# Two transformer layers with mixed attention, gated feed-forward and adaptive modulation

A Trainium2 kernel in Tile, and a series of changes to it. Each change is traced through the code, then its result is given.

`run` walks a list of groups; each streams a weight matrix in blocks by DMA into `raw` tiles, splits every half block into an F32R `hi` part on ScalarE and a `lo` remainder on VectorE, and multiplies on TensorE with three products per pair. A group accumulates in up to six PSUM banks drawn from eight slots of tag `"b"`. Its `done` or `after` hook reads the banks at the end, either at once or through steps queued with `later`. Attention, pooling and the queued steps are generators in `self.sides`, and `tick` advances each of them once between half blocks; spare VectorE time goes to `ada_side`. Tile supplies semaphores and slots, and `tc.manual_schedule()` keeps the emitted order on each engine.

## The kernel

This version passes the check below. Parts that the changes do not touch are left out, as marked.

~~~python
import numpy as np
import concourse.bass as bass
import concourse.tile as tile
from concourse import mybir
F32 = mybir.dt.float32
F32R = mybir.dt.float32r
AF = mybir.ActivationFunctionType
ALU = mybir.AluOpType
AX = mybir.AxisListType
D = 2048
T = 256
DFF1 = 5632
DFF2 = 8192
EPS = 1e-6
NEG = -1e30
VEC = {}
_n = 0
for _name, _w in (("pre_mix", 16), ("pre_ffn", 16), ("n_attn", 16), ("n_mlp", 16), ("g_swa", 8), ("g_fox", 8),
                  ("p_scale", 8), ("c", 32), ("b_ada", 96), ("conv", 352)):
    VEC[_name] = (_n, _n + _w)
    _n += _w
NVEC = _n
class Meter:
    def __init__(self, engine, cost):
        self.engine, self.cost, self.work = engine, cost, 0.0
    def __getattr__(self, name):
        f = getattr(self.engine, name)
        def call(*args, **kw):
            out = kw["out"] if "out" in kw else args[0]
            n = 1
            for w in out.shape[1:]:
                n *= w
            self.work += self.cost(name, n, args)
            return f(*args, **kw)
        return call
def pe_cost(name, n, args):
# ... lines 37 to 40 left out
    k, m = args[1].shape[0], args[1].shape[-1]
    return max(n / 600, 0.11) / (2 if m <= 64 else 1)
def dve_cost(name, n, args):
    return 0.06 + n / (1920 if name in ("tensor_scalar", "tensor_copy") else 960)
class Group:
    def __init__(self, name, nk, width, load, banks, xs, conv=None, before=None, prep=None, after=None, side=None, done=None):
        self.name, self.nk, self.width, self.load, self.banks, self.xs = name, nk, width, load, banks, xs
        self.conv, self.before, self.prep, self.after, self.side, self.done = conv, before, prep, after, side, done
        self.kpc = max(1, 1024 // width)
        self.nb = nk // (2 * self.kpc)
def a_banks(nf, col0=0):
    return [[("A", 256 * j, col0 + 128 * (i + j)) for j in range(min(2, nf - i))] for i in range(0, nf, 2)]
def b_banks(widths, col0=0):
    out = []
    for tt in range(2):
        c = col0
        for n in widths:
            out.append([("B", 0, n, tt, c)])
            c += n
    return out
class Kernel:
    def __init__(self, tc, a, out, es):
        self.tc, self.nc, self.a, self.out = tc, tc.nc, a, out
        self.pe = Meter(tc.nc.tensor, pe_cost)
        self.dve = Meter(tc.nc.vector, dve_cost)
        self.spare = 0.0
        self.fill = None
        P = lambda n, b, **k: es.enter_context(tc.tile_pool(name=n, bufs=b, **k))
        self.ps = P("ps", 8, space=bass.MemoryType.PSUM)
        self.cst = P("cst", 1)
        self.gen = None
        self.raw_p = P("raw", 4)
        self.w_p = P("w", 4)
        self.a8_p = P("a8", 8)
        self.p4_p = P("p4", 9)
        self.row_p = P("row", 1)
        self.p2_p = P("p2", 6)
        self.sm_p = P("sm", 8)
        self.sides = []
        self.n = 0
    def bank(self, tag="aux"):
        self.n += 1
        return self.ps.tile([128, 512], F32, tag="b", name=f"b{self.n}_{tag}")
    def A8(self, shape, dt=F32):
        self.n += 1
        return self.a8_p.tile(shape, dt, tag="a8", name=f"a8_{self.n}")
    def P4(self, shape, dt=F32):
        self.n += 1
        return self.p4_p.tile(shape, dt, tag="p4", name=f"p4_{self.n}")
    def P2(self, w, dt=F32):
        self.n += 1
        return self.p2_p.tile([128, w], dt, tag="p2", name=f"p2_{self.n}")
    def sm(self, w):
        self.n += 1
        return self.sm_p.tile([128, w], F32, tag="sm", name=f"sm_{self.n}")
    def const(self, name, shape, dt=F32):
        return self.cst.tile(shape, dt, tag=name, name=name)
    def vec(self, name, i, n=1):
        o = VEC[name][0] + i
        return self.vecs[:, o:o + n]
    def run(self, groups):
        nc = self.nc
        blocks = [(g, b) for g in groups for b in range(g.nb)]
        raws, ws = {}, {}
        dma_p = [0]
        conv_p = [0]
        def dma_to(i):
            while dma_p[0] <= min(i, len(blocks) - 1):
                g, b = blocks[dma_p[0]]
                self.n += 1
                t = self.raw_p.tile([128, 2080], F32, tag="raw", name=f"raw{self.n}")
                g.load(t[:, :2 * g.kpc * g.width].rearrange("p (k f) -> p k f", f=g.width), b)
                raws[dma_p[0]] = t
                dma_p[0] += 1
        def conv_to(j):
            while conv_p[0] <= min(j, 2 * len(blocks) - 1):
                i, u = divmod(conv_p[0], 2)
                dma_to(i + 2)
                g, b = blocks[i]
                w = g.kpc * g.width
                self.n += 1
                hi = self.w_p.tile([128, 1040], F32R, tag="hi", name=f"hi{self.n}")[:, :w]
                lo = self.w_p.tile([128, 1040], F32R, tag="lo", name=f"lo{self.n}")[:, :w]
                raw = raws[i][:, u * w:(u + 1) * w]
                views = g.conv or (lambda d, r: [(d, r)])
                for h, r in views(hi, raw):
                    nc.scalar.copy(h, r)
                for (l, r), (h, _) in zip(views(lo, raw), views(hi, raw)):
                    self.dve.tensor_tensor(out=l, in0=r, in1=h.bitcast(F32), op=ALU.subtract)
                ws[conv_p[0]] = (hi, lo)
                if u:
                    raws.pop(i)
                conv_p[0] += 1
        banks = None
        for i, (g, b) in enumerate(blocks):
            last = b == g.nb - 1
            conv_to(2 * i + 3)
            if b == 0:
                if g.before:
                    g.before()
                if g.side:
                    self.sides += g.side()
                banks = None
            if g.prep:
                g.prep(b)
            if banks is None:
                banks = [self.bank(g.name) for _ in g.banks]
            w2 = [ws.pop(2 * i), ws.pop(2 * i + 1)]
            def unit(bank, prog, u):
                for kk in range(g.kpc):
                    k = (2 * b + u) * g.kpc + kk
                    w = [t[:, kk * g.width:(kk + 1) * g.width] for t in w2[u]]
                    self.products(bank, prog, w, g.xs(k), k == 0, k == g.nk - 1)
            nb = len(banks)
            if not last:
                for u in range(2):
                    if u:
                        conv_to(2 * i + 4)
                    for bank, prog in zip(banks, g.banks):
                        unit(bank, prog, u)
                    self.tick()
                continue
            for n, (bank, prog) in enumerate(zip(banks, g.banks)):
                unit(bank, prog, 0)
                unit(bank, prog, 1)
                if n == (nb - 1) // 2 and nb > 1:
                    self.tick()
                if g.done:
                    g.done(n, bank)
            self.tick()
            if g.after:
                g.after(banks)
    def products(self, bank, prog, w, x, first, last):
        nc = self.nc
        (wh, wl), (xh, xl) = w, x
        for n, op in enumerate(prog):
            passes = ((wh, xh), (wh, xl), (wl, xh))
            for m, (ww, xx) in enumerate(passes):
                if op[0] == "A":
                    _, o, c = op
                    dst, lhsT, rhs = bank[:, o:o + 256], ww[:, c:c + 128], xx
                else:
                    _, o, w_, tt, c = op
                    dst, lhsT, rhs = bank[:, o:o + w_], xx[:, 128 * tt:128 * tt + 128], ww[:, c:c + w_]
                self.pe.matmul(dst, lhsT, rhs, start=first and n == 0 and m == 0,
                                 stop=last and n == len(prog) - 1 and m == 2, skip_group_check=True)
    def tick(self):
        for s in list(self.sides):
            if next(s, "end") == "end":
                self.sides.remove(s)
        spare = 0.95 * self.pe.work - self.dve.work
        self.spare = min(self.spare + spare - getattr(self, "last_spare", spare), 4.0)
        self.last_spare = spare
        while self.fill and self.spare >= 1.3:
            before = self.dve.work
            if next(self.fill, "end") == "end":
                self.fill = None
            self.spare -= self.dve.work - before
            self.last_spare -= self.dve.work - before
    def later(self, *steps, every=1):
        def gen():
            for f in steps:
                for _ in range(every):
                    yield
                f()
        self.sides.append(gen())
    def drain(self, gen):
        if gen in self.sides:
# ... lines 209 to 211 left out
    def loader(self, w, k0, c0, n):
        def load(t, b):
            rows = 128 * t.shape[1]
            r = k0 + rows * b
            self.nc.sync.dma_start(out=t, in_=w[r:r + rows, c0:c0 + n].rearrange("(k p) f -> p k f", p=128))
        return load
    def make_ht(self, src, gain, shift=None):
        nc = self.nc
        his = [self.A8([128, 8, 256], F32R) for _ in range(2)]
        los = [self.A8([128, 8, 256], F32R) for _ in range(2)]
        done = [0]
        def emit(i):
            bk = self.bank()
            for f in range(2):
                for tt in range(2):
                    self.pe.transpose(bk[:, 256 * f + 128 * tt:256 * f + 128 * tt + 128], src(tt, 2 * i + f), self.ident)
            h = his[i // 4][:, 2 * i % 8:2 * i % 8 + 2]
            l = los[i // 4][:, 2 * i % 8:2 * i % 8 + 2]
            if shift is None:
# ... lines 231 to 246 left out
        def need(n):
            while done[0] < min(n, 8):
                emit(done[0])
                done[0] += 1
        def xs(k):
            return his[k // 8][:, k % 8], los[k // 8][:, k % 8]
# ... lines 253 to 263 left out
    def square_sum(self, src, acc, w=512):
        j = self.P2(512)
        self.nc.scalar.activation(j[:, :w], src, AF.Square, accum_out=acc)
# ... lines 267 to 278 left out
    def attn1(self, jobs, v_of, evac, bias, sink):
        nc = self.nc
        n = len(jobs)
        S, Z, DEN, PT = {}, {}, {}, {}
# ... lines 283 to 294 left out
        def soft(i):
            h = jobs[i][3]
            s = S.pop(i)
            z = self.P2(512)
            st = self.sm(8)
            if sink:
                nc.gpsimd.tensor_copy(out=z[:, 0:386:385], in_=self.sink8[:, h:h + 1].to_broadcast([128, 2]))
                self.dve.scalar_tensor_tensor(out=z[:, 1:385], in0=self.distm, scalar=-8.0 * 2.0 ** (-8.0 * (h + 1) / 16),
                                               in1=s[:, 0:384], op0=ALU.mult, op1=ALU.add)
                r0, r1 = slice(0, 129), slice(129, 386)
            else:
                for o, w, tt in ((0, 128, 0), (128, 256, 1)):
                    self.dve.scalar_tensor_tensor(out=z[:, 1 + o:1 + o + w], in0=s[:, o:o + w],
                                                   scalar=self.c8[:, 16 * tt + h:16 * tt + h + 1],
                                                   in1=self.foxm[:, o:o + w], op0=ALU.add, op1=ALU.add)
                r0, r1 = slice(1, 129), slice(129, 385)
            self.dve.tensor_reduce(out=st[:, 0:1], in_=z[:, r0], axis=AX.X, op=ALU.max, negate=True)
            self.dve.tensor_reduce(out=st[:, 1:2], in_=z[:, r1], axis=AX.X, op=ALU.max, negate=True)
            self.dve.tensor_scalar(out=st[:, 2:4], in0=st[:, 0:2], scalar1=0.125, scalar2=None, op0=ALU.mult)
            nc.scalar.activation(z[:, r0], z[:, r0], AF.Exp, bias=st[:, 2:3], scale=0.125, accum_out=st[:, 4:5])
            nc.scalar.activation(z[:, r1], z[:, r1], AF.Exp, bias=st[:, 3:4], scale=0.125, accum_out=st[:, 5:6])
            Z[i], DEN[i] = z, st
        def norm(i):
            z, st = Z[i], DEN.pop(i)
            self.dve.reciprocal(out=st[:, 6:8], in_=st[:, 4:6])
            self.dve.tensor_scalar(out=z[:, 1:129], in0=z[:, 1:129], scalar1=st[:, 6:7], scalar2=None, op0=ALU.mult)
            self.dve.tensor_scalar(out=z[:, 129:385], in0=z[:, 129:385], scalar1=st[:, 7:8], scalar2=None, op0=ALU.mult)
        def trans(i):
            z = Z.pop(i)
            t = self.bank()
            for m in range(3):
                self.pe.transpose(t[:, 128 * m:128 * m + 128], z[:, 1 + 128 * m:129 + 128 * m], self.ident)
            pt = self.P2(512)
            nc.scalar.copy(pt[:, :384], t[:, :384])
            PT[i] = pt
        def pv(i):
            o = self.bank()
            for kt in range(2):
                for e in (i - 1, i):
                    half, h = jobs[e][2], jobs[e][3]
                    p = slice(64 * half, 64 * half + 64)
                    if kt == 0:
                        self.pe.matmul(o[p, 0:256], v_of(h, 0), PT[e][:, 0:256], start=True, stop=False,
                                         skip_group_check=True)
                    else:
                        self.pe.matmul(o[p, 128:256], v_of(h, 1), PT[e][:, 256:384], start=False, stop=True,
                                         skip_group_check=True)
            PT.pop(i - 1)
            PT.pop(i)
            evac(i // 2, o)
        for i in range(n + 3):
            if i < n:
                qk(i)
            if 0 <= i - 2 < n:
                trans(i - 2)
            if 0 <= i - 3 < n and (i - 3) % 2:
                pv(i - 3)
            if i < n:
                soft(i)
            if 0 <= i - 1 < n:
                norm(i - 1)
            yield
    def o_evac(self, his, los, gain, acc, base=0):
        nc = self.nc
        def evac(i, o):
            k = base + i
            g = gain[:, k:k + 1]
            nc.scalar.activation(his[:, k], o[:, 0:256], AF.Copy, scale=g)
            self.dve.scalar_tensor_tensor(out=los[:, k], in0=o[:, 0:256], scalar=g, in1=his[:, k].bitcast(F32),
                                           op0=ALU.mult, op1=ALU.subtract)
            if k == 0:
                nc.scalar.activation(acc, o[:, 0:256], AF.Square)
            else:
                sq = self.P2(512)
                nc.scalar.activation(sq[:, :256], o[:, 0:256], AF.Square)
                nc.gpsimd.tensor_tensor(out=acc, in0=acc, in1=sq[:, :256], op=ALU.add)
        return evac
    def token_rstd(self, acc, n):
# ... lines 373 to 378 left out
        s = self.cst.tile([128, 4], F32, tag=f"tr{self.n}", name=f"tr{self.n}")
# ... lines 380 to 382 left out
    def ada_side(self):
        order = [t for s in (1, 0, 2, 4, 3, 5) for t in range(16 * s, 16 * s + 16)]
        raw = {}
        def dma(e):
            if e < len(order):
                self.n += 1
                t = self.raw_p.tile([128, 2080], F32, tag="raw", name=f"raw{self.n}")
                f = order[e]
                self.nc.sync.dma_start(out=t[:, :D], in_=self.a["w_ada"][128 * f:128 * f + 128])
                raw[e] = t
        dma(0)
        for e, f in enumerate(order):
            r = raw.pop(e)[:, :D]
            if f < 32:
                junk = self.P4([128, D], mybir.dt.bfloat16)
                self.dve.scalar_tensor_tensor(out=junk, in0=r, scalar=1.0, in1=self.srow[1],
                                              op0=ALU.mult, op1=ALU.mult, accum_out=self.adac[:, f:f + 1])
                yield
            self.dve.scalar_tensor_tensor(out=r, in0=r, scalar=1.0, in1=self.srow[0],
                                          op0=ALU.mult, op1=ALU.mult, accum_out=self.ada[:, f:f + 1])
            if f % 16 == 15:
                s = f // 16
                for t in (self.ada, self.adac)[:1 + (s < 2)]:
                    c = t[:, 16 * s:16 * s + 16]
                    self.dve.tensor_tensor(out=c, in0=c, in1=self.vec("b_ada", 16 * s, 16), op=ALU.add)
                self.ada_done.add(s)
            dma(e + 1)
            yield
    def ada_need(self, qs):
        if not set(qs) <= self.ada_done:
            print("ada late", qs, self.ada_done)
        while not set(qs) <= self.ada_done:
            next(self.ada_gen)
    def row_of(self, cols, tile_=None):
        nc = self.nc
        t = tile_ if tile_ is not None else self.A8([128, D])
        for c in range(4):
            bk = self.bank()
            for i in range(4):
                k = 4 * c + i
                self.pe.matmul(bk[:, 128 * i:128 * i + 128], cols[:, k:k + 1].to_broadcast([128, 128]), self.ident,
                                 start=i == 0, stop=i == 3, skip_group_check=True)
            if c % 2:
                self.dve.tensor_copy(out=t[:, 512 * c:512 * c + 512], in_=bk)
            else:
                nc.scalar.copy(t[:, 512 * c:512 * c + 512], bk)
        return t
    def main(self):
# ... lines 431 to 460 left out
        ac.copy(self.sel, sel_f)
        self.ada = self.const("ada", [128, 96])
        self.adac = self.const("adac", [128, 32])
        self.ada_done = set()
        ss = self.sm(8)
        for tt in range(2):
# ... lines 467 to 477 left out
        for v in range(2):
            t = self.row_p.tile([128, D], F32, tag=f"srow{v}", name=f"srow{v}")
# ... lines 480 to 527 left out
        def x_prep(b):
            need(b + 3)
        def v_before():
            self.fill = self.ada_gen
# ... lines 532 to 552 left out
        def pairs(tiles):
            return [t[:, 2 * i:2 * i + 2].rearrange("p j t -> p (j t)") for t in tiles for i in range(2)]
        def qa_after(banks):
            st["qa"] = qa = [self.P4([128, 4, 256]) for _ in range(2)]
            copy_out(pairs(qa), banks)
        def qa_conv(d, r):
            return [(d.rearrange("p (j s d) -> p s j d", s=2, d=64), r.rearrange("p (s j d) -> p s j d", s=2, d=64))]
        groups.append(Group("qa", 16, 1024, self.loader(w_in, 0, 0, 1024), a_banks(8), xs, conv=qa_conv, after=qa_after))
        def swa():
# ... lines 562 to 566 left out
            return [self.attn1(jobs, v_of, self.o_evac(hi, lo, self.vec("g_swa", 0, 8), acc), None, True)]
        def fox(part):
            if part == 0:
                st["ob"] = [self.A8([128, 8, 256], F32R) for _ in range(2)]
# ... lines 571 to 577 left out
        def load_halves(t, w, c0):
            for k in range(2):
                sy.dma_start(out=t[:, k].rearrange("p (s f) -> p s f", s=2),
                             in_=w[128 * k:128 * k + 128].rearrange("p (s f) -> p s f", s=2)[:, :, c0:c0 + 512])
        def qk_group(part):
            def load(t, b):
                load_halves(t, w_in[256 * b:256 * b + 256, 1280:3328], 512 * part)
            def after(banks):
                st["qk", part] = qk = [self.P4([128, 4, 256]) for _ in range(2)]
                copy_out(pairs(qk), banks)
# ... lines 588 to 590 left out
        def pair_rows(w, r0, n, c0):
            def at(j, m):
                return w[r0:r0 + 128 * n, c0:c0 + 1024].rearrange("(s j d) c -> s d j c", s=2, d=64)[:, :, j:j + m]
            return at
        def load_pairs(t, src):
            for s in range(2):
                sy.dma_start(out=t[64 * s:64 * s + 64], in_=src[s])
        def wo_a(half):
            rows = pair_rows(w_out, 0, 8, 1024 * half)
            def load(t, b):
                load_pairs(t, rows(2 * b, 2))
            def before():
                st["ra"] = self.token_rstd(st["acc_a"], 1024)
                st["m"] = [self.A8([128, D]) for _ in range(2)]
            def after(banks):
                for tt in range(2):
                    for c in range(2):
                        dst = st["m"][tt][:, 1024 * half + 512 * c:1024 * half + 512 * c + 512]
                        r = st["ra"][:, tt:tt + 1]
                        ac.activation(dst, banks[2 * tt + c], AF.Copy, scale=r)
# ... lines 611 to 613 left out
        def wo_b(half):
            def before():
                for s in list(self.sides):
                    self.drain(s)
                st["rb"] = self.token_rstd(st["acc_b"], 1024)
                st["row"] = self.row(a["post_mix_g"])
                st["x"] = [self.A8([128, D]) for _ in range(2)]
                for tt in range(2):
                    sy.dma_start(out=st["x"][tt], in_=a["x"][128 * tt:128 * tt + 128])
                st["ss"] = self.sm(8)
            def done(n, bank):
                tt, c = divmod(n, 2)
                cols = slice(1024 * half + 512 * c, 1024 * half + 512 * c + 512)
                m = st["m"][tt][:, cols]
                self.dve.scalar_tensor_tensor(out=m, in0=bank, scalar=st["rb"][:, tt:tt + 1], in1=m,
                                              op0=ALU.mult, op1=ALU.add)
                i = 4 * tt + 2 * half + c
                self.square_sum(m, st["ss"][:, i:i + 1])
                self.dve.tensor_tensor(out=m, in0=m, in1=st["row"](cols), op=ALU.mult)
            return Group(f"wo_b{half}", 8, 1024, self.loader(w_out, 1024, 1024 * half, 1024), b_banks((512, 512)),
                         lambda k: (st["ob"][0][:, k], st["ob"][1][:, k]), before=before if half == 0 else None, done=done)
        groups += [wo_a(0), wo_a(1), wo_b(0), wo_b(1)]
        def residual(y, x, ss):
# ... lines 637 to 653 left out
        def up(g):
            def load(t, b):
                load_halves(t, a["w_up"][256 * b:256 * b + 256], 512 * g)
            def after(banks):
                cw = lambda t, f: self.vecs[:, VEC["conv"][0] + 4 * t + f:VEC["conv"][0] + 4 * t + f + 1]
                gs[g] = out = [None, None]
                gv = []
                def taps(s, i):
                    if not gv:
                        gv.extend(self.P4([128, 4, 256]) for _ in range(2))
                    t = 44 * s + 4 * g + i
                    p = banks[2 * s + i // 2][:, 256 * (i % 2):256 * (i % 2) + 256]
                    d = gv[s][:, i]
                    ac.activation(d, p, AF.Identity, scale=cw(t, 2), bias=cw(t, 3))
                    self.dve.scalar_tensor_tensor(out=d[:, 1:256], in0=p[:, 0:255], scalar=cw(t, 1), in1=d[:, 1:256],
                                                  op0=ALU.mult, op1=ALU.add)
                    self.dve.scalar_tensor_tensor(out=d[:, 2:256], in0=p[:, 0:254], scalar=cw(t, 0), in1=d[:, 2:256],
                                                  op0=ALU.mult, op1=ALU.add)
                def act(i):
                    gate, val = gv[0][:, i:i + 2], gv[1][:, i:i + 2]
                    ac.activation(gate, gate, AF.Gelu_apprx_tanh)
                    self.dve.tensor_tensor(out=val, in0=gate, in1=val, op=ALU.mult)
                def split(i):
                    if i == 0:
                        out[:] = [self.P4([128, 4, 256], F32R) for _ in range(2)]
                    val, hi, lo = gv[1][:, i:i + 2], out[0][:, i:i + 2], out[1][:, i:i + 2]
                    ac.copy(hi, val)
                    self.dve.tensor_tensor(out=lo, in0=val, in1=hi.bitcast(F32), op=ALU.subtract)
                self.later(*[lambda i=i: (taps(0, i), taps(1, i)) for i in range(4)],
                           *[lambda f=f, i=i: f(i) for i in (0, 2) for f in (act, split)])
            return Group(f"up{g}", 16, 1024, load, a_banks(8), lambda k: ht["xs"](k),
                         before=up_before if g == 0 else None, prep=(lambda b: ht["need"](b + 3)) if g == 0 else None,
                         after=after)
        def accumulate(y, bank, n, half, first):
            tt, c = divmod(n, 2)
            d = y[tt][:, 1024 * half + 512 * c:1024 * half + 512 * c + 512]
            if first:
                ac.copy(d, bank)
            else:
                self.dve.tensor_tensor(out=d, in0=bank, in1=d, op=ALU.add)
        def down(us, half, w, per, xk, first, last, extra=None):
            k0 = 128 * per * us[0]
            def before():
                if first and half == 0:
                    st["y"] = [self.A8([128, D]) for _ in range(2)]
                if last and half == 0:
                    st["row"] = self.row(a["post_ffn_g"])
                    st["ss"] = self.sm(8)
            def done(n, bank):
                if last:
                    accumulate(st["y"], bank, n, half, first)
                    last(n, half)
            def after(banks):
                if not last:
                    self.later(*[lambda n=n: accumulate(st["y"], banks[n], n, half, first) for n in range(4)])
                if extra:
                    extra(half)
            return Group(f"dn{us[0]}{half}", per * len(us), 1024, self.loader(w, k0, 1024 * half, 1024), b_banks((512, 512)),
                         xk, before=before, done=done, after=after)
        def last1(n, half):
            tt, c = divmod(n, 2)
            cols = slice(1024 * half + 512 * c, 1024 * half + 512 * c + 512)
            i = 4 * tt + 2 * half + c
# ... lines 717 to 719 left out
        def dn1(us, first=False, last=None, extra=None):
            xk = lambda k: (gs[us[k // 4]][0][:, k % 4], gs[us[k // 4]][1][:, k % 4])
            return [down(us, half, a["w_down"], 4, xk, first, last, extra) for half in range(2)]
        def ctx_prep(half):
            if not half:
                return
            ct = [[self.P4([128, 1024]) for _ in range(2)] for _ in range(2)]
# ... lines 727 to 787 left out
            def turn():
                yield
                rope(r[:, :512], t[:, 0:512].rearrange("p (j t) -> p j t", j=2))
                yield
# ... lines 792 to 794 left out
        def u_after(banks):
            st["u"] = u = [self.P4([128, 1024]) for _ in range(2)]
            copy_out([u[tt][:, 512 * c:512 * c + 512] for tt in range(2) for c in range(2)], banks)
# ... lines 798 to 842 left out
        def q_conv(d, r):
            return [(d[:, 512 * h:512 * h + 512].rearrange("p (i s d) -> p s i d", s=2, d=64),
                     r[:, 512 * h:512 * h + 512].rearrange("p (s i d) -> p s i d", s=2, d=64)) for h in range(2)]
        groups.append(Group("q", 16, 1024, self.loader(w_in2, 0, 0, 1024), a_banks(8), lambda k: ht["xs"](k),
                            conv=q_conv, after=q_after, side=lambda: [pool_side()]))
        def attn2():
# ... lines 849 to 858 left out
            S, Z, DEN, PT, O = {}, {}, {}, {}, {}
# ... lines 860 to 868 left out
            def soft(e):
                i, qt, s = jobs[e]
                h = head(i, s)
                z = self.P2(516)
                t = self.sm(8)
                nc.gpsimd.tensor_copy(out=z[:, 512:513], in_=sinks[:, 16 + h:17 + h])
                self.dve.tensor_tensor(out=z[:, 0:512], in0=S.pop(e), in1=lm[:, 512 * qt:512 * qt + 512], op=ALU.add)
                self.dve.tensor_reduce(out=t[:, 0:1], in_=z[:, 0:513], axis=AX.X, op=ALU.max, negate=True)
                self.dve.tensor_scalar(out=t[:, 1:2], in0=t[:, 0:1], scalar1=0.125, scalar2=None, op0=ALU.mult)
                ac.activation(z[:, 0:513], z[:, 0:513], AF.Exp, bias=t[:, 1:2], scale=0.125, accum_out=t[:, 2:3])
                Z[e], DEN[e] = z, t
            def norm(e):
                t = DEN.pop(e)
                self.dve.reciprocal(out=t[:, 3:4], in_=t[:, 2:3])
                self.dve.tensor_scalar(out=Z[e][:, 0:512], in0=Z[e][:, 0:512], scalar1=t[:, 3:4], scalar2=None, op0=ALU.mult)
            def trans(e):
                z = Z.pop(e)
                bk = self.bank()
                for m in range(4):
                    self.pe.transpose(bk[:, 128 * m:128 * m + 128], z[:, 128 * m:128 * m + 128], self.ident)
                pt = self.P2(516)
                ac.copy(pt[:, :512], bk)
                PT[e] = pt
            def pv(e):
                i, qt, _ = jobs[e]
                if qt == 0:
                    O[i] = self.bank()
                o = O[i]
                for kt in range(4):
                    for x in (e - 1, e):
                        s = jobs[x][2]
                        src, r = (kv, kt) if kt < 2 else (ckv, kt - 2)
                        g = 2 * (i // 4) + s
                        self.pe.matmul(o[64 * s:64 * s + 64, 128 * qt:128 * qt + 128],
                                         src[:, 512 + 256 * r + 64 * g:576 + 256 * r + 64 * g],
                                         PT[x][:, 128 * kt:128 * kt + 128], start=kt == 0, stop=kt == 3,
                                         skip_group_check=True)
                PT.pop(e - 1)
                PT.pop(e)
                if qt:
                    ac.copy(hi[:, i], o[:, 0:256])
                    self.dve.tensor_tensor(out=lo[:, i], in0=o[:, 0:256], in1=hi[:, i].bitcast(F32), op=ALU.subtract)
                    O.pop(i)
            for e in range(n + 3):
                if e < n:
                    qk(e)
                if 0 <= e - 2 < n:
                    trans(e - 2)
                if 0 <= e - 3 < n and (e - 3) % 2:
                    pv(e - 3)
                if e < n:
                    soft(e)
                if 0 <= e - 1 < n:
                    norm(e - 1)
                if e % 2:
                    yield
        w_out2 = a["w_out_2"]
        def gated(n, bank, half, row, sums=None):
            x = st["x"]
            tt, c = divmod(n, 2)
            cols = slice(1024 * half + 512 * c, 1024 * half + 512 * c + 512)
            t = self.P2(512)
            self.dve.tensor_tensor(out=t[:, :512], in0=bank, in1=row[:, cols], op=ALU.mult)
            self.dve.tensor_tensor(out=x[tt][:, cols], in0=x[tt][:, cols], in1=t[:, :512], op=ALU.add)
            if sums is not None:
                i = 4 * tt + 2 * half + c
                self.square_sum(x[tt][:, cols], sums[:, i:i + 1])
        def wo2_p(half):
            def before():
                self.ada_need((2,))
                st["ga"] = self.row_of(self.ada[:, 32:48])
            return Group(f"wo2_p{half}", 8, 1024, self.loader(w_out2, 1024, 1024 * half, 1024), b_banks((512, 512)),
                         lambda k: (st["pool"][0][:, k], st["pool"][1][:, k]), before=before if half == 0 else None,
                         done=lambda n, bank: gated(n, bank, half, st["ga"]), side=(lambda: [attn2()]) if half == 0 else None)
        def wo2_a(half):
            def load(t, b):
                hh, j = b // 2, 2 * (b % 2)
                load_pairs(t, pair_rows(w_out2, 512 * hh, 4, 1024 * half)(j, 2))
            def before():
                for s in list(self.sides):
                    self.drain(s)
                st["ss"] = self.sm(8)
            return Group(f"wo2_a{half}", 8, 1024, load, b_banks((512, 512)),
                         lambda k: (st["at"][0][:, k], st["at"][1][:, k]), before=before if half == 0 else None,
                         done=lambda n, bank: gated(n, bank, half, st["ga"], st["ss"]))
        groups += [wo2_p(0), wo2_p(1), wo2_a(0), wo2_a(1)]
        def up2_before():
# ... lines 956 to 959 left out
            ht["need"], ht["xs"] = self.make_ht(lambda tt, k: xs_[tt][:, 128 * k:128 * k + 128],
                                                gain_of("n_mlp", self.ada[:, 64:80], "gain_m"), self.ada[:, 48:64])
        def up2(g):
            def after(banks):
                gs[g] = hi, lo = [], []
                def split(i):
                    if i % 2 == 0:
                        hi.append(self.P4([128, 4, 256], F32R))
                        lo.append(self.P4([128, 4, 256], F32R))
                    t = self.P2(512)
                    t2 = t[:, :512].rearrange("p (j t) -> p j t", j=2)
                    h, l = [x[i // 2][:, 2 * (i % 2):2 * (i % 2) + 2] for x in (hi, lo)]
                    ac.activation(t[:, :512], banks[i], AF.Relu)
                    self.dve.scalar_tensor_tensor(out=t[:, :512], in0=banks[i], scalar=0.0, in1=t[:, :512],
                                                  op0=ALU.max, op1=ALU.mult)
                    ac.copy(h, t2)
                    self.dve.tensor_tensor(out=l, in0=t2, in1=h.bitcast(F32), op=ALU.subtract)
                self.later(*[lambda i=i: split(i) for i in range(4)])
            return Group(f"mup{g}", 16, 1024, self.loader(a["w_mlp_up"], 0, 1024 * g, 1024), a_banks(8),
                         lambda k: ht["xs"](k), before=up2_before if g == 0 else None,
                         prep=(lambda b: ht["need"](b + 3)) if g == 0 else None, after=after)
        def dn2(u):
            xk = lambda k: (gs[u][0][k // 4][:, k % 4], gs[u][1][k // 4][:, k % 4])
            k0 = 1024 * u
            def after(half):
                def fold(tt):
                    y = st["y"][tt][:, 1024 * half:1024 * half + 1024]
                    x = st["x"][tt][:, 1024 * half:1024 * half + 1024]
                    self.dve.tensor_tensor(out=y, in0=y, in1=st["gm"][:, 1024 * half:1024 * half + 1024], op=ALU.mult)
                    self.dve.tensor_tensor(out=x, in0=x, in1=y, op=ALU.add)
                def f(banks):
                    if u == 0 and half == 0:
                        st["y"] = [self.A8([128, D]) for _ in range(2)]
                    if u < 7:
                        steps = [lambda n=n: accumulate(st["y"], banks[n], n, half, u == 0) for n in range(4)]
                        if u == 6:
                            steps += [lambda: fold(0), lambda: fold(1)]
                        self.later(*steps)
                return f
            def done(half):
                def f(n, bank):
                    if u == 7:
                        gated(n, bank, half, st["gm"], st["ss"])
                return f
            def before():
                if u == 6:
                    self.ada_need((5,))
                    st["gm"] = self.row_of(self.ada[:, 80:96])
                if u == 7:
                    st["row"] = self.row(a["final_norm_w"])
                    st["ss"] = self.sm(8)
            return [Group(f"mdn{u}{half}", 8, 1024, self.loader(a["w_mlp_down"], k0, 1024 * half, 1024), b_banks((512, 512)),
                          xk, before=before if half == 0 else None, after=after(half), done=done(half)) for half in range(2)]
        groups += [up2(0)]
        for g in range(1, 8):
            groups.append(up2(g))
            groups += dn2(g - 1)
        groups += dn2(7)
        self.run(groups)
        for tt in range(2):
            r = self.rstd(st["ss"][:, 4 * tt:4 * tt + 4], D)
            for c in range(2):
                cols = slice(1024 * c, 1024 * c + 1024)
                x = st["x"][tt][:, cols]
                self.dve.scalar_tensor_tensor(out=x, in0=x, scalar=r, in1=st["row"](cols), op0=ALU.mult, op1=ALU.mult)
                sy.dma_start(out=self.out[128 * tt:128 * tt + 128, cols], in_=x)
def body(tc, a, out):
    from contextlib import ExitStack
    with ExitStack() as es:
        k = Kernel(tc, a, out, es)
        with tc.manual_schedule():
            k.main()
def arrays(inp):
    f = np.float32
    g = {n: np.ascontiguousarray(np.asarray(v)) for n, v in inp.items()}
    cols = lambda v: v.reshape(-1, 128).T
    g_swa = g["grp_swa_g"][0].reshape(2, 8, 64).transpose(1, 0, 2).reshape(-1)
    conv = np.concatenate([g["conv_w"][0], g["conv_b"]], 0)
    conv = conv.reshape(4, 88, 128).transpose(2, 1, 0).reshape(128, 352)
    vecs = np.concatenate([
        cols(g["pre_mix_g"][0]), cols(g["pre_ffn_g"][0]), cols(g["norm_attn_w_2"][0]), cols(g["norm_mlp_w_2"][0]),
        cols(g_swa), cols(g["grp_fox_g"][0]), cols(g["pool_scale_2"][0]), cols(g["c_2"][0]), cols(g["c_ctx_2"]),
        cols(g["b_ada_2"][0]), conv], 1)
    out = {
        "x": g["x"][0], "ctx": g["ctx_2"][0], "w_in": g["w_in"][0], "w_out": g["w_out"][0], "w_up": g["w_up"][0],
        "w_down": g["w_down"][0], "w_ada": g["w_ada_2"][0].T, "w_in_2": g["w_in_2"][0], "w_out_2": g["w_out_2"][0],
        "w_mlp_up": g["w_mlp_up_2"][0], "w_mlp_down": g["w_mlp_down_2"][0],
        "pool_w": g["pool_w_2"][0].reshape(1024, 256),
        "post_mix_g": g["post_mix_g"][0], "post_ffn_g": g["post_ffn_g"][0], "final_norm_w": g["final_norm_w_2"],
        "vecs": vecs, "heads": np.concatenate([g["b_forget"][0], g["sinks"][0], g["attn_sink_2"][0]]),
    }
    i = np.arange(128)
    q, k = i[:, None], i[None, :]
    out["ident"] = np.eye(128, dtype=f)
    out["tri"] = np.concatenate([q <= k, np.ones((128, 128))], 1).astype(f)
    causal = np.where(q >= k, 0, NEG)
    out["foxm"] = np.concatenate([causal, np.zeros((128, 128)), causal], 1).astype(f)
    d0 = np.where(q >= k, q - k, -NEG)
    d1 = np.where(q + 128 - k < 128, q + 128 - k, -NEG)
    out["distm"] = np.concatenate([d0, d1, d0], 1).astype(f)
    sel = np.zeros((128, 16), f)
    for o in (0, 32, 64, 96):
        sel[o:o + 16] = np.eye(16)
    out["sel"] = sel
    perm = np.zeros((128, 128), f)
    for m in range(128):
        if m % 32 < 16:
            perm[m + 16, m] = -1
        else:
            perm[m - 16, m] = 1
    out["perm"] = perm
    t = np.arange(T)
    freq = (f(10000.0) ** (-np.arange(0, 32, 2, dtype=f) / f(32))).astype(f)
    dd = i % 64
    pos = np.where((dd < 32)[:, None], (t // 64)[None], (t % 64)[None]).astype(f)
    ang = (pos * freq[dd % 16][:, None]).astype(f)
    out["rope"] = np.concatenate([np.cos(ang), np.sin(ang)], 1).astype(f)
    lat = [np.concatenate([np.where(np.abs(q + 128 * n - t[None]) <= 128, 0, NEG), np.zeros((128, 256))], 1) for n in range(2)]
    out["latm"] = np.concatenate(lat, 1).astype(f)
    band = []
    for w in (2, 4, 8, 16):
        lo_, hi_ = np.clip(t - w // 2, 0, T), np.clip(t - w // 2 + w, 0, T)
        m = ((t[:, None] >= lo_[None]) & (t[:, None] < hi_[None])) / (hi_ - lo_)[None] - np.eye(T)
        band += [m[:128], m[128:]]
    out["band"] = np.concatenate(band, 1).astype(f)
    return {n: np.ascontiguousarray(v) for n, v in out.items()}
def kernel(**inputs):
# ... lines 1087 to 1090 left out
    a = {n: nc.dram_tensor(f"in_{n}", v.shape, F32, kind="ExternalInput").ap() for n, v in arr.items()}
    out = nc.dram_tensor("out", (T, D), F32, kind="ExternalOutput").ap()
# ... lines 1093 to 1097 left out
~~~

## The check

Each version is built for the chip and then run in the instruction-level simulator with its race detector on. The run must end, and the outputs must be finite and agree with the reference within bounds. A version can fail by a data race (a PSUM bank conflict among them), a semaphore race, a deadlock, NaN or inf, wrong values, a read of memory that it has not written, or a refusal by the build. The simulator fills memory that was never written with NaN and refuses most reads of bytes that still belong to an earlier tile. Tile gives a tile its slot at its first write; tiles of one tag take their slots in the order in which the code first writes them, while other ready work may be reordered; a deadlock over slots is found when the kernel is built.

## Change 1, to the kernel above

~~~diff
--- before.py
+++ after.py
@@ -78,9 +78,9 @@
         self.sm_p = P("sm", 8)
         self.sides = []
         self.n = 0
-    def bank(self, tag="aux"):
+    def bank(self):
         self.n += 1
-        return self.ps.tile([128, 512], F32, tag="b", name=f"b{self.n}_{tag}")
+        return self.ps.tile([128, 512], F32, tag="b", name=f"b{self.n}")
     def A8(self, shape, dt=F32):
         self.n += 1
         return self.a8_p.tile(shape, dt, tag="a8", name=f"a8_{self.n}")
@@ -144,7 +144,7 @@
             if g.prep:
                 g.prep(b)
             if banks is None:
-                banks = [self.bank(g.name) for _ in g.banks]
+                banks = [self.bank() for _ in g.banks]
             w2 = [ws.pop(2 * i), ws.pop(2 * i + 1)]
             def unit(bank, prog, u):
                 for kk in range(g.kpc):
@@ -679,8 +679,11 @@
                     val, hi, lo = gv[1][:, i:i + 2], out[0][:, i:i + 2], out[1][:, i:i + 2]
                     ac.copy(hi, val)
                     self.dve.tensor_tensor(out=lo, in0=val, in1=hi.bitcast(F32), op=ALU.subtract)
-                self.later(*[lambda i=i: (taps(0, i), taps(1, i)) for i in range(4)],
-                           *[lambda f=f, i=i: f(i) for i in (0, 2) for f in (act, split)])
+                steps = []
+                for i in (0, 2):
+                    steps += [lambda s=s, j=j: taps(s, j) for j in (i, i + 1) for s in range(2)]
+                    steps += [lambda i=i: act(i), lambda i=i: split(i)]
+                self.later(*steps)
             return Group(f"up{g}", 16, 1024, load, a_banks(8), lambda k: ht["xs"](k),
                          before=up_before if g == 0 else None, prep=(lambda b: ht["need"](b + 3)) if g == 0 else None,
                          after=after)
@@ -939,7 +942,7 @@
                 st["ga"] = self.row_of(self.ada[:, 32:48])
             return Group(f"wo2_p{half}", 8, 1024, self.loader(w_out2, 1024, 1024 * half, 1024), b_banks((512, 512)),
                          lambda k: (st["pool"][0][:, k], st["pool"][1][:, k]), before=before if half == 0 else None,
-                         done=lambda n, bank: gated(n, bank, half, st["ga"]), side=(lambda: [attn2()]) if half == 0 else None)
+                         after=lambda banks: self.later(*[lambda n=n: gated(n, banks[n], half, st["ga"]) for n in range(4)]), side=(lambda: [attn2()]) if half == 0 else None)
         def wo2_a(half):
             def load(t, b):
                 hh, j = b // 2, 2 * (b % 2)
@@ -974,7 +977,7 @@
                                                   op0=ALU.max, op1=ALU.mult)
                     ac.copy(h, t2)
                     self.dve.tensor_tensor(out=l, in0=t2, in1=h.bitcast(F32), op=ALU.subtract)
-                self.later(*[lambda i=i: split(i) for i in range(4)])
+                self.later(*[lambda i=i: split(i) for i in range(4)], every=2)
             return Group(f"mup{g}", 16, 1024, self.loader(a["w_mlp_up"], 0, 1024 * g, 1024), a_banks(8),
                          lambda k: ht["xs"](k), before=up2_before if g == 0 else None,
                          prep=(lambda b: ht["need"](b + 3)) if g == 0 else None, after=after)
~~~

The change drops the name argument of `bank`, interleaves `taps`, `act` and `split` in `up`, defers `wo2_p`'s `gated` through `self.later`, and gives `up2`'s `split` `every=2`. Two things are to be checked: whether `attn2` can always get a bank while deferred `gated` steps hold theirs, and whether `taps` and `split` free their banks before later groups need those slots.

`wo2_p0` ends after eight ticks with four banks unread. `wo2_p1` first writes four more ahead of its first tick, on which the unfinished `attn2` wants a ninth of eight; `gated` starts one tick later. This place is faulty, but the first layer's `up` groups run earlier.

In `up`, queued step k runs on tick k + 1. `taps(0, 3)` and `taps(1, 3)`, the last readers of `banks[1]` and `banks[3]`, are steps 9 and 10: ticks 10 and 11. The group list is left out; the `dn1` behind an `up` is taken to read older results, since `gs[g]` holds `None` until `split(0)` on tick 7. It spans at most two, since three need 6 + 2 (`gv`) + 2 (`out`) tiles in nine `p4` slots. Two give `nk` = 8 and eight ticks per half.

Half 1 therefore starts with two `up` banks and half 0's four held, `accumulate` being merely queued. It takes two slots, and TensorE stops at its third bank. The next tick's `taps(1, 2)` frees nothing. `conv_to(2 * i + 4)` then wants a fifth `hi`; the oldest of four awaits the stopped matmuls. ScalarE waits there, ahead of `taps(0, 3)` and `taps(1, 3)`: a closed circle.

Verdict: it deadlocks.

Result: the version deadlocked.

~~~text
DeadlockException: Deadlock detected!
Tile b675_5763 (needed by I-5771, InstMatmult from kernel.py::34) is waiting for a slot of tag 'b' of pool 'ps' (bufs=8); all of that tag's slots are held by b612_5065, b614_5067, b651_5592, b652_5593, b653_5594, b654_5595, b673_5761, b674_5762.
Tile hi678_5783 (needed by I-5785, InstTensorCopy from kernel.py::127) is waiting for a slot of tag 'hi' of pool 'w' (bufs=4); all of that tag's slots are held by hi665_5695, hi666_5713, hi671_5753, hi672_5757.
Tile raw679_5804 (needed by I-5805, InstDMACopy from kernel.py::391) is waiting for a slot of tag 'raw' of pool 'raw' (bufs=4); all of that tag's slots are held by raw664_5693, raw669_5734, raw670_5751, raw677_5780.
If the tiles on a line above must be live at the same time, raise bufs= for their tag or give some of them another tag.
[cut]
~~~

## Change 2, to the kernel above

~~~diff
--- before.py
+++ after.py
@@ -939,7 +939,7 @@
                 st["ga"] = self.row_of(self.ada[:, 32:48])
             return Group(f"wo2_p{half}", 8, 1024, self.loader(w_out2, 1024, 1024 * half, 1024), b_banks((512, 512)),
                          lambda k: (st["pool"][0][:, k], st["pool"][1][:, k]), before=before if half == 0 else None,
-                         done=lambda n, bank: gated(n, bank, half, st["ga"]), side=(lambda: [attn2()]) if half == 0 else None)
+                         after=lambda banks: self.later(*[lambda n=n: gated(n, banks[n], half, st["ga"]) for n in range(4)]), side=(lambda: [attn2()]) if half == 0 else None)
         def wo2_a(half):
             def load(t, b):
                 hh, j = b // 2, 2 * (b % 2)
~~~

The change moves `wo2_p`'s four `gated` calls from `done`, bank by bank, to steps queued with `self.later` when the group ends. Two things are to be checked: whether every bank that `attn2` or the next group first writes can get one of the eight slots while unread banks await `gated`, and whether all deferred additions to `st["x"]` precede `wo2_a`'s sums.

Each `wo2_p` group has `nk` = 8: four banks and eight ticks. `attn2` joins `self.sides` with `wo2_p0` and, after four ticks with one `rope` each, does two iterations per tick. Eight values of `i`, two `qt` and two `s` make 32 jobs; after `wo2_p0` it stands at `e` = 8. A `later` generator only yields on its first tick, so `wo2_p0`'s first `gated` is emitted on `wo2_p1`'s second tick.

`wo2_p1` writes its four banks before its first tick: 4 + 4 of 8. On that tick `qk(8)` needs a ninth for its scores, and TensorE stops. `soft(8)` reads `S.pop(e)` on VectorE and was emitted ahead of every `gated`; the Trainium skill (PSUM — Partial Sum Buffer) calls that queue strict FIFO. So TensorE waits for a slot, the slot for `gated`, `gated` for `soft(8)`, and `soft(8)` for TensorE. `wo2_p1`'s own banks are queued for reading only at its end.

`wo2_a0`'s `before` drains all of `self.sides` ahead of its own sums, so the additions are emitted in order, but that point is never reached.

Verdict: it deadlocks.

Result: the version deadlocked.

~~~text
DeadlockException: Deadlock detected!
Tile b1409_aux_13472 (needed by I-13473, InstMatmult from kernel.py::34) is waiting for a slot of tag 'b' of pool 'ps' (bufs=8); all of that tag's slots are held by b1340_wo2_p0_13133, b1341_wo2_p0_13134, b1342_wo2_p0_13135, b1343_wo2_p0_13136, b1405_wo2_p1_13456, b1406_wo2_p1_13457, b1407_wo2_p1_13458, b1408_wo2_p1_13459.
Tile raw1472_13791 (needed by I-13792, InstDMACopy from kernel.py::597) is waiting for a slot of tag 'raw' of pool 'raw' (bufs=4); all of that tag's slots are held by raw1368_13267, raw1402_13446, raw1420_13519, raw1446_13655.
If the tiles on a line above must be live at the same time, raise bufs= for their tag or give some of them another tag.
  line 1093, in kernel: with tile.TileContext(nc) as tc:
~~~

## Change 3, to the kernel above

~~~diff
--- before.py
+++ after.py
@@ -144,7 +144,7 @@
             if g.prep:
                 g.prep(b)
             if banks is None:
-                banks = [self.bank(g.name) for _ in g.banks]
+                banks = [self.bank() for _ in g.banks]
             w2 = [ws.pop(2 * i), ws.pop(2 * i + 1)]
             def unit(bank, prog, u):
                 for kk in range(g.kpc):
@@ -679,8 +679,11 @@
                     val, hi, lo = gv[1][:, i:i + 2], out[0][:, i:i + 2], out[1][:, i:i + 2]
                     ac.copy(hi, val)
                     self.dve.tensor_tensor(out=lo, in0=val, in1=hi.bitcast(F32), op=ALU.subtract)
-                self.later(*[lambda i=i: (taps(0, i), taps(1, i)) for i in range(4)],
-                           *[lambda f=f, i=i: f(i) for i in (0, 2) for f in (act, split)])
+                steps = []
+                for i in (0, 2):
+                    steps += [lambda s=s, j=j: taps(s, j) for j in (i, i + 1) for s in range(2)]
+                    steps += [lambda i=i: act(i), lambda i=i: split(i)]
+                self.later(*steps)
             return Group(f"up{g}", 16, 1024, load, a_banks(8), lambda k: ht["xs"](k),
                          before=up_before if g == 0 else None, prep=(lambda b: ht["need"](b + 3)) if g == 0 else None,
                          after=after)
@@ -939,7 +942,7 @@
                 st["ga"] = self.row_of(self.ada[:, 32:48])
             return Group(f"wo2_p{half}", 8, 1024, self.loader(w_out2, 1024, 1024 * half, 1024), b_banks((512, 512)),
                          lambda k: (st["pool"][0][:, k], st["pool"][1][:, k]), before=before if half == 0 else None,
-                         done=lambda n, bank: gated(n, bank, half, st["ga"]), side=(lambda: [attn2()]) if half == 0 else None)
+                         after=lambda banks: self.later(*[lambda n=n: gated(n, banks[n], half, st["ga"]) for n in range(4)]), side=(lambda: [attn2()]) if half == 0 else None)
         def wo2_a(half):
             def load(t, b):
                 hh, j = b // 2, 2 * (b % 2)
@@ -974,7 +977,7 @@
                                                   op0=ALU.max, op1=ALU.mult)
                     ac.copy(h, t2)
                     self.dve.tensor_tensor(out=l, in0=t2, in1=h.bitcast(F32), op=ALU.subtract)
-                self.later(*[lambda i=i: split(i) for i in range(4)])
+                self.later(*[lambda i=i: split(i) for i in range(4)], every=2)
             return Group(f"mup{g}", 16, 1024, self.loader(a["w_mlp_up"], 0, 1024 * g, 1024), a_banks(8),
                          lambda k: ht["xs"](k), before=up2_before if g == 0 else None,
                          prep=(lambda b: ht["need"](b + 3)) if g == 0 else None, after=after)
~~~

The change leaves group banks with the default name, splits `up`'s deferred work into twelve interleaved steps, defers `wo2_p`'s `gated` calls, and spaces `up2`'s `split` steps two ticks apart. Two things are to be checked: whether `attn2`'s banks find slots while `gated` is pending, and whether the banks read by `taps` and `split` are released in time for the following down groups.

`wo2_p0`'s four banks wait for `gated` steps that start on `wo2_p1`'s second tick. `wo2_p1` writes four banks before its first, on which `attn2`, still short of its last jobs, needs a ninth slot. That is a fault, yet the first layer's `up` and `dn1` groups come ahead of it. The default name changes no slot.

Of the twelve steps, step k runs on tick k + 1. `banks[1]` is last read by `taps(0, 3)`, step 9, and `banks[3]` by `taps(1, 3)`, step 10. The group list is left out; a `dn1` right behind an `up` covers at most two earlier ones: three results, `gv` and the new `out` would be ten tiles on nine `p4` slots. With two, `nk` = 8 and half 0 has eight ticks.

At half 1's first writes, two `up` banks and half 0's four occupy six slots; two more go to half 1, and its third bank finds none. The following tick runs `taps(1, 2)` and frees nothing. `conv_to(2 * i + 4)` then needs a fifth `hi`, whose slot awaits the stopped matmuls. ScalarE halts there, in front of both freeing `taps`, and the circle closes.

Verdict: it deadlocks.

Result: the version deadlocked.

~~~text
DeadlockException: Deadlock detected!
Tile b675_aux_5763 (needed by I-5771, InstMatmult from kernel.py::34) is waiting for a slot of tag 'b' of pool 'ps' (bufs=8); all of that tag's slots are held by b612_aux_5065, b614_aux_5067, b651_aux_5592, b652_aux_5593, b653_aux_5594, b654_aux_5595, b673_aux_5761, b674_aux_5762.
Tile hi678_5783 (needed by I-5785, InstTensorCopy from kernel.py::127) is waiting for a slot of tag 'hi' of pool 'w' (bufs=4); all of that tag's slots are held by hi665_5695, hi666_5713, hi671_5753, hi672_5757.
Tile raw679_5804 (needed by I-5805, InstDMACopy from kernel.py::391) is waiting for a slot of tag 'raw' of pool 'raw' (bufs=4); all of that tag's slots are held by raw664_5693, raw669_5734, raw670_5751, raw677_5780.
[cut]
~~~

## Change 4, to the kernel above

~~~diff
--- before.py
+++ after.py
@@ -144,7 +144,7 @@
             if g.prep:
                 g.prep(b)
             if banks is None:
-                banks = [self.bank(g.name) for _ in g.banks]
+                banks = [self.bank() for _ in g.banks]
             w2 = [ws.pop(2 * i), ws.pop(2 * i + 1)]
             def unit(bank, prog, u):
                 for kk in range(g.kpc):
@@ -939,7 +939,7 @@
                 st["ga"] = self.row_of(self.ada[:, 32:48])
             return Group(f"wo2_p{half}", 8, 1024, self.loader(w_out2, 1024, 1024 * half, 1024), b_banks((512, 512)),
                          lambda k: (st["pool"][0][:, k], st["pool"][1][:, k]), before=before if half == 0 else None,
-                         done=lambda n, bank: gated(n, bank, half, st["ga"]), side=(lambda: [attn2()]) if half == 0 else None)
+                         after=lambda banks: self.later(*[lambda n=n: gated(n, banks[n], half, st["ga"]) for n in range(4)]), side=(lambda: [attn2()]) if half == 0 else None)
         def wo2_a(half):
             def load(t, b):
                 hh, j = b // 2, 2 * (b % 2)
~~~

The change gives group banks the default name suffix and turns `wo2_p`'s per-bank `gated` calls into steps queued by `self.later` after the group. Two things are to be checked: whether draining `self.sides` in list order lets `attn2` obtain its banks while `gated` steps still hold four, and whether `wo2_p0`'s banks are released without waiting on work that itself needs their slots.

The default suffix alters a name only; the slot tag stays `"b"`. Two `wo2_p` groups give 16 ticks, so `attn2` would reach `wo2_a0`'s `before` with `e` = 24 to 34 left, listed ahead of `wo2_p1`'s queued steps. Those iterations need a bank for `qk`'s scores, one for `trans`, emptied by `ac.copy(pt[:, :512], bk)`, and one for `O[i]`. Four slots remain beside the four awaiting `gated`, so draining in list order holds.

`wo2_p0`'s banks are queued for `gated` when that group ends. The generator yields on `wo2_p1`'s first tick, and the first `gated` follows on the second. Before the first tick `wo2_p1` has written its own four banks, so all eight slots are taken.

On that first tick `attn2` continues at `e` = 8, and `qk(8)` needs a ninth bank for its scores. TensorE stops there. VectorE, kept in emitted order by `tc.manual_schedule()`, has `soft(8)` with its `S.pop(e)` ahead of `gated`. `gated` waits for `soft(8)`, that for TensorE, and TensorE for a slot that only `gated` can free.

Verdict: it deadlocks.

Result: the version deadlocked.

~~~text
DeadlockException: Deadlock detected!
Tile b1409_aux_13472 (needed by I-13473, InstMatmult from kernel.py::34) is waiting for a slot of tag 'b' of pool 'ps' (bufs=8); all of that tag's slots are held by b1340_aux_13133, b1341_aux_13134, b1342_aux_13135, b1343_aux_13136, b1405_aux_13456, b1406_aux_13457, b1407_aux_13458, b1408_aux_13459.
Tile raw1472_13791 (needed by I-13792, InstDMACopy from kernel.py::597) is waiting for a slot of tag 'raw' of pool 'raw' (bufs=4); all of that tag's slots are held by raw1368_13267, raw1402_13446, raw1420_13519, raw1446_13655.
If the tiles on a line above must be live at the same time, raise bufs= for their tag or give some of them another tag.
  line 1093, in kernel: with tile.TileContext(nc) as tc:
~~~

## Change 5, to the kernel above

~~~diff
--- before.py
+++ after.py
@@ -78,9 +78,9 @@
         self.sm_p = P("sm", 8)
         self.sides = []
         self.n = 0
-    def bank(self, tag="aux"):
+    def bank(self):
         self.n += 1
-        return self.ps.tile([128, 512], F32, tag="b", name=f"b{self.n}_{tag}")
+        return self.ps.tile([128, 512], F32, tag="b", name=f"b{self.n}")
     def A8(self, shape, dt=F32):
         self.n += 1
         return self.a8_p.tile(shape, dt, tag="a8", name=f"a8_{self.n}")
@@ -144,7 +144,7 @@
             if g.prep:
                 g.prep(b)
             if banks is None:
-                banks = [self.bank(g.name) for _ in g.banks]
+                banks = [self.bank() for _ in g.banks]
             w2 = [ws.pop(2 * i), ws.pop(2 * i + 1)]
             def unit(bank, prog, u):
                 for kk in range(g.kpc):
@@ -939,7 +939,7 @@
                 st["ga"] = self.row_of(self.ada[:, 32:48])
             return Group(f"wo2_p{half}", 8, 1024, self.loader(w_out2, 1024, 1024 * half, 1024), b_banks((512, 512)),
                          lambda k: (st["pool"][0][:, k], st["pool"][1][:, k]), before=before if half == 0 else None,
-                         done=lambda n, bank: gated(n, bank, half, st["ga"]), side=(lambda: [attn2()]) if half == 0 else None)
+                         after=lambda banks: self.later(*[lambda n=n: gated(n, banks[n], half, st["ga"]) for n in range(4)]), side=(lambda: [attn2()]) if half == 0 else None)
         def wo2_a(half):
             def load(t, b):
                 hh, j = b // 2, 2 * (b % 2)
~~~

The change removes the `tag` parameter from `bank` and postpones `wo2_p`'s `gated` calls to `self.later` steps that run on subsequent ticks. Two things are to be checked: whether no remaining caller passes `bank` an argument, and whether the eight PSUM slots cover both `wo2_p` groups' banks and those of `attn2` until each deferred `gated` has read its bank.

The call in `run` becomes `self.bank()`, and the printed calls in `make_ht`, `trans`, `pv` and `row_of` already pass nothing. `ps.tile` still gets `tag="b"`, so the tiles share the same eight slots. This place holds.

`wo2_p0` has four blocks and eight ticks. `attn2`, started as its side, covers `e` = 0 to 7 in them, after four ticks of `rope`, out of 32 jobs (eight `i`, two `qt`, two `s`). At the group's end the four banks are unread and `later` holds four `gated` steps; its first `next` only yields. `wo2_p1` then first writes four banks in half block 0, and no tick lies between. The count is 4 + 4 = 8.

The tick that follows resumes `attn2` at `e` = 8. `qk(8)` must write scores into PSUM and finds no slot, so TensorE halts. `soft(8)`, which reads those scores with `S.pop(e)`, stands on VectorE ahead of the first `gated`, emitted one tick later. VectorE waits for TensorE, and TensorE waits for a bank whose last reader is stuck behind `soft(8)`. `wo2_p1`'s banks await steps queued still later, so no slot can come free.

Verdict: it deadlocks.

Result: the version deadlocked.

~~~text
DeadlockException: Deadlock detected!
Tile b1409_13472 (needed by I-13473, InstMatmult from kernel.py::34) is waiting for a slot of tag 'b' of pool 'ps' (bufs=8); all of that tag's slots are held by b1340_13133, b1341_13134, b1342_13135, b1343_13136, b1405_13456, b1406_13457, b1407_13458, b1408_13459.
Tile raw1472_13791 (needed by I-13792, InstDMACopy from kernel.py::597) is waiting for a slot of tag 'raw' of pool 'raw' (bufs=4); all of that tag's slots are held by raw1368_13267, raw1402_13446, raw1420_13519, raw1446_13655.
If the tiles on a line above must be live at the same time, raise bufs= for their tag or give some of them another tag.
  line 1093, in kernel: with tile.TileContext(nc) as tc:
~~~

## Change 6, to the kernel above

~~~diff
--- before.py
+++ after.py
@@ -78,9 +78,9 @@
         self.sm_p = P("sm", 8)
         self.sides = []
         self.n = 0
-    def bank(self, tag="aux"):
+    def bank(self):
         self.n += 1
-        return self.ps.tile([128, 512], F32, tag="b", name=f"b{self.n}_{tag}")
+        return self.ps.tile([128, 512], F32, tag="b", name=f"b{self.n}")
     def A8(self, shape, dt=F32):
         self.n += 1
         return self.a8_p.tile(shape, dt, tag="a8", name=f"a8_{self.n}")
@@ -144,7 +144,7 @@
             if g.prep:
                 g.prep(b)
             if banks is None:
-                banks = [self.bank(g.name) for _ in g.banks]
+                banks = [self.bank() for _ in g.banks]
             w2 = [ws.pop(2 * i), ws.pop(2 * i + 1)]
             def unit(bank, prog, u):
                 for kk in range(g.kpc):
@@ -974,7 +974,7 @@
                                                   op0=ALU.max, op1=ALU.mult)
                     ac.copy(h, t2)
                     self.dve.tensor_tensor(out=l, in0=t2, in1=h.bitcast(F32), op=ALU.subtract)
-                self.later(*[lambda i=i: split(i) for i in range(4)])
+                self.later(*[lambda i=i: split(i) for i in range(4)], every=2)
             return Group(f"mup{g}", 16, 1024, self.loader(a["w_mlp_up"], 0, 1024 * g, 1024), a_banks(8),
                          lambda k: ht["xs"](k), before=up2_before if g == 0 else None,
                          prep=(lambda b: ht["need"](b + 3)) if g == 0 else None, after=after)
~~~

The change removes the name argument from `bank` and spaces the four deferred `split` steps of each `up2` group two ticks apart. Two things are to be checked: whether `split(3)` releases its bank early enough for the second half of the following `dn2` pair to get four banks, and whether both tiles in `gs[g]`'s `hi` and `lo` are complete before `dn2(g)` reads them.

With `every=2` step k runs on tick 2k + 1, so the four `split` calls fall on ticks 3, 5, 7 and 9. The first half of the `dn2` pair behind `up2(g)` has `nk` = 8 and eight ticks. Its second half thus starts with `banks[3]` and the first half's four banks held, takes three slots, and its fourth bank waits. `split(3)` is emitted on the tick directly after these matmuls. Ahead of it, `conv_to(2 * i + 3)` fills four `hi` and `lo` slots whose earlier halves are already read; the fifth, `conv_to(2 * i + 4)`, comes after the tick. Nothing before `split(3)` on ScalarE or VectorE needs the fourth bank, so both reads of `banks[3]` finish and TensorE proceeds.

`split(0)` and `split(2)` append the `hi` and `lo` tiles, and `split(1)` and `split(3)` complete them by tick 9. `dn2(0)` follows the 16 ticks of `up2(1)`; every later `dn2(g)` follows the 16 ticks of `dn2(g-1)`. Two `up2` results take eight of nine `p4` slots. Each `xk` view is therefore written before its matmul.

Verdict: it passes the check.

Result: the version passed the check.

## Change 7, to the kernel above

~~~diff
--- before.py
+++ after.py
@@ -20,6 +20,7 @@
     VEC[_name] = (_n, _n + _w)
     _n += _w
 NVEC = _n
+PACE, FILL_SPARE = 3, 1.3
 class Meter:
     def __init__(self, engine, cost):
         self.engine, self.cost, self.work = engine, cost, 0.0
@@ -64,6 +65,7 @@
         self.pe = Meter(tc.nc.tensor, pe_cost)
         self.dve = Meter(tc.nc.vector, dve_cost)
         self.spare = 0.0
+        self.wait, self.pace = 0, PACE
         self.fill = None
         P = lambda n, b, **k: es.enter_context(tc.tile_pool(name=n, bufs=b, **k))
         self.ps = P("ps", 8, space=bass.MemoryType.PSUM)
@@ -101,9 +103,8 @@
     def run(self, groups):
         nc = self.nc
         blocks = [(g, b) for g in groups for b in range(g.nb)]
-        raws, ws = {}, {}
+        raws, his, los = {}, [], []
         dma_p = [0]
-        conv_p = [0]
         def dma_to(i):
             while dma_p[0] <= min(i, len(blocks) - 1):
                 g, b = blocks[dma_p[0]]
@@ -112,29 +113,35 @@
                 g.load(t[:, :2 * g.kpc * g.width].rearrange("p (k f) -> p k f", f=g.width), b)
                 raws[dma_p[0]] = t
                 dma_p[0] += 1
-        def conv_to(j):
-            while conv_p[0] <= min(j, 2 * len(blocks) - 1):
-                i, u = divmod(conv_p[0], 2)
-                dma_to(i + 2)
-                g, b = blocks[i]
-                w = g.kpc * g.width
+        def part(j):
+            i, u = divmod(j, 2)
+            g = blocks[i][0]
+            w = g.kpc * g.width
+            return g.conv or (lambda d, r: [(d, r)]), raws[i][:, u * w:(u + 1) * w], w
+        def hi_to(j):
+            while len(his) <= min(j, 2 * len(blocks) - 1):
+                dma_to(len(his) // 2 + 2)
+                views, raw, w = part(len(his))
                 self.n += 1
                 hi = self.w_p.tile([128, 1040], F32R, tag="hi", name=f"hi{self.n}")[:, :w]
-                lo = self.w_p.tile([128, 1040], F32R, tag="lo", name=f"lo{self.n}")[:, :w]
-                raw = raws[i][:, u * w:(u + 1) * w]
-                views = g.conv or (lambda d, r: [(d, r)])
                 for h, r in views(hi, raw):
                     nc.scalar.copy(h, r)
-                for (l, r), (h, _) in zip(views(lo, raw), views(hi, raw)):
+                his.append(hi)
+        def lo_to(j):
+            while len(los) <= min(j, 2 * len(blocks) - 1):
+                n = len(los)
+                hi_to(n)
+                views, raw, w = part(n)
+                self.n += 1
+                lo = self.w_p.tile([128, 1040], F32R, tag="lo", name=f"lo{self.n}")[:, :w]
+                for (l, r), (h, _) in zip(views(lo, raw), views(his[n], raw)):
                     self.dve.tensor_tensor(out=l, in0=r, in1=h.bitcast(F32), op=ALU.subtract)
-                ws[conv_p[0]] = (hi, lo)
-                if u:
-                    raws.pop(i)
-                conv_p[0] += 1
+                los.append(lo)
         banks = None
         for i, (g, b) in enumerate(blocks):
             last = b == g.nb - 1
-            conv_to(2 * i + 3)
+            lo_to(2 * i)
+            hi_to(2 * i + 3)
             if b == 0:
                 if g.before:
                     g.before()
@@ -145,7 +152,7 @@
                 g.prep(b)
             if banks is None:
                 banks = [self.bank(g.name) for _ in g.banks]
-            w2 = [ws.pop(2 * i), ws.pop(2 * i + 1)]
+            w2 = [(his[j], los[j]) if j < len(los) else None for j in (2 * i, 2 * i + 1)]
             def unit(bank, prog, u):
                 for kk in range(g.kpc):
                     k = (2 * b + u) * g.kpc + kk
@@ -154,20 +161,26 @@
             nb = len(banks)
             if not last:
                 for u in range(2):
-                    if u:
-                        conv_to(2 * i + 4)
+                    lo_to(2 * i + u)
+                    hi_to(2 * i + u + 3)
+                    w2[u] = his[2 * i + u], los[2 * i + u]
                     for bank, prog in zip(banks, g.banks):
                         unit(bank, prog, u)
                     self.tick()
+                    lo_to(2 * i + u + 3)
                 continue
+            lo_to(2 * i + 1)
+            w2 = [(his[j], los[j]) for j in (2 * i, 2 * i + 1)]
             for n, (bank, prog) in enumerate(zip(banks, g.banks)):
                 unit(bank, prog, 0)
                 unit(bank, prog, 1)
                 if n == (nb - 1) // 2 and nb > 1:
                     self.tick()
+                    lo_to(2 * i + 3)
                 if g.done:
                     g.done(n, bank)
             self.tick()
+            lo_to(2 * i + 3)
             if g.after:
                 g.after(banks)
     def products(self, bank, prog, w, x, first, last):
@@ -349,10 +362,10 @@
                 trans(i - 2)
             if 0 <= i - 3 < n and (i - 3) % 2:
                 pv(i - 3)
+            if 0 <= i - 1 < n:
+                norm(i - 1)
             if i < n:
                 soft(i)
-            if 0 <= i - 1 < n:
-                norm(i - 1)
             yield
     def o_evac(self, his, los, gain, acc, base=0):
         nc = self.nc
@@ -409,8 +422,6 @@
             dma(e + 1)
             yield
     def ada_need(self, qs):
-        if not set(qs) <= self.ada_done:
-            print("ada late", qs, self.ada_done)
         while not set(qs) <= self.ada_done:
             next(self.ada_gen)
     def row_of(self, cols, tile_=None):
@@ -916,10 +927,10 @@
                     trans(e - 2)
                 if 0 <= e - 3 < n and (e - 3) % 2:
                     pv(e - 3)
+                if 0 <= e - 1 < n:
+                    norm(e - 1)
                 if e < n:
                     soft(e)
-                if 0 <= e - 1 < n:
-                    norm(e - 1)
                 if e % 2:
                     yield
         w_out2 = a["w_out_2"]
@@ -1027,8 +1038,7 @@
     from contextlib import ExitStack
     with ExitStack() as es:
         k = Kernel(tc, a, out, es)
-        with tc.manual_schedule():
-            k.main()
+        k.main()
 def arrays(inp):
     f = np.float32
     g = {n: np.ascontiguousarray(np.asarray(v)) for n, v in inp.items()}
~~~

The change splits weight conversion into `hi_to` and `lo_to` with separate look-ahead, emits `norm` before `soft` in both attentions, and removes `tc.manual_schedule()`. Two things are to be checked: whether each `raw`, `hi` and `lo` tile's last reader is emitted before its four-slot tag needs that slot again, and whether the kernel's order-dependent slots and PSUM accumulation hold under Tile's own scheduling.

At block i `hi_to(2 * i + 3)` occupies four slots, halves 2i to 2i + 3; half 2i + 4 is requested at u = 1, after all matmuls on half 2i. `lo_to` reaches at most 2i + 3 while half 2i is in use, again four. A `raw` tile's last reader is still its second `lo` subtract. When block i + 3 is loaded, `lo` has passed 2i + 1, leaving three weight tiles and one of `ada_side`; loading i + 4 follows `lo_to(2 * i + u + 3)`, with the same count. Block 0 loads four weight tiles, and the first `tick` leaves `self.spare` at 0.0, so no fifth joins.

These readers precede the next first write in code order, and one tag takes slots in that order. A conversion or load thus has its slot once the instructions ahead of it in code order are scheduled. But for `ada_side`'s `junk` tiles in `p4`, the other tags keep their order of first writes, and dropping the order on each engine removes waits and adds none. `norm(i - 1)` uses the previous iteration's `Z` and still precedes its `trans`.

The Trainium skill (PSUM — Partial Sum Buffer) says a `first_mm` matmul clears the bank's written bits on the quadrants that it writes. Within one tile, Tile serializes same-bank accesses of two engines and keeps TensorE's own in queue order, so the `start` matmul stays ahead of the other products and of every read.

Verdict: it passes the check.

Result: the version passed the check.

## Change 8, to the kernel above

~~~diff
--- before.py
+++ after.py
@@ -679,8 +679,11 @@
                     val, hi, lo = gv[1][:, i:i + 2], out[0][:, i:i + 2], out[1][:, i:i + 2]
                     ac.copy(hi, val)
                     self.dve.tensor_tensor(out=lo, in0=val, in1=hi.bitcast(F32), op=ALU.subtract)
-                self.later(*[lambda i=i: (taps(0, i), taps(1, i)) for i in range(4)],
-                           *[lambda f=f, i=i: f(i) for i in (0, 2) for f in (act, split)])
+                steps = []
+                for i in (0, 2):
+                    steps += [lambda s=s, j=j: taps(s, j) for j in (i, i + 1) for s in range(2)]
+                    steps += [lambda i=i: act(i), lambda i=i: split(i)]
+                self.later(*steps)
             return Group(f"up{g}", 16, 1024, load, a_banks(8), lambda k: ht["xs"](k),
                          before=up_before if g == 0 else None, prep=(lambda b: ht["need"](b + 3)) if g == 0 else None,
                          after=after)
~~~

The change breaks `up`'s deferred work into twelve steps, finishing `taps`, `act` and `split` for columns 0 and 1 before starting columns 2 and 3. Two things are to be checked: whether `banks[1]` and `banks[3]`, now read later, are free before subsequent groups need their slots, and whether `gs[g]` is fully written before the `dn1` group that reads it.

Step k of the queue runs on tick k + 1. `taps(0, 3)`, last reader of `banks[1]`, is step 9, and `taps(1, 3)`, last of `banks[3]`, step 10: ticks 10 and 11. The group list is left out; the `dn1` behind an `up` is taken to read older results, since `gs[g]` holds `None` until `split(0)` on tick 7, and it spans at most two, since three put 6 + 2 (`gv`) + 2 (`out`) tiles on nine `p4` slots. Two give `nk` = 8 and eight ticks per half.

Half 1 so starts with `banks[1]`, `banks[3]` and half 0's four held; their `accumulate` steps are only queued. It takes two slots, and TensorE stops at its third bank. The next tick's `taps(1, 2)` frees none. `conv_to(2 * i + 4)` then needs a fifth `hi`; four halves hold the slots until the stopped matmuls read the first. ScalarE, in emitted order under `tc.manual_schedule()`, waits there with `taps(0, 3)` and `taps(1, 3)` behind it. VectorE's subtract waits for that copy. The circle is closed.

`split(2)` falls on tick 13, within the two halves' 16, so `gs[g]` would be written before its own `dn1`.

Verdict: it deadlocks.

Result: the version deadlocked.

~~~text
DeadlockException: Deadlock detected!
Tile b675_dn01_5763 (needed by I-5771, InstMatmult from kernel.py::34) is waiting for a slot of tag 'b' of pool 'ps' (bufs=8); all of that tag's slots are held by b612_up2_5065, b614_up2_5067, b651_dn00_5592, b652_dn00_5593, b653_dn00_5594, b654_dn00_5595, b673_dn01_5761, b674_dn01_5762.
Tile hi678_5783 (needed by I-5785, InstTensorCopy from kernel.py::127) is waiting for a slot of tag 'hi' of pool 'w' (bufs=4); all of that tag's slots are held by hi665_5695, hi666_5713, hi671_5753, hi672_5757.
Tile raw679_5804 (needed by I-5805, InstDMACopy from kernel.py::391) is waiting for a slot of tag 'raw' of pool 'raw' (bufs=4); all of that tag's slots are held by raw664_5693, raw669_5734, raw670_5751, raw677_5780.
[cut]
~~~
